# A change to a kernel

A Trainium2 kernel in Tile for eight cores. Each change is traced through the code before it is run; then its result is given, and at the end why.

## The inputs

From the reference program:

~~~python
D_MODEL = 1024
BATCH = 1
SEQ = 512
DEPTH = 1
N_META = 16
FOURIER_GROUPS = 4
FOURIER_GROUP_DIM = 128
FOURIER_WIDTH = FOURIER_GROUPS * FOURIER_GROUP_DIM
CONV_HEADS = 8
CONV_HEAD_DIM = 64
CONV_WIDTH = CONV_HEADS * CONV_HEAD_DIM
CONV_TAPS = 3
N_BRANCHES = 2
D_FF = 2816
RMS_EPS = 1e-6
IN_COLS = FOURIER_WIDTH + 3 * CONV_WIDTH + N_BRANCHES * D_MODEL
DILATED_PATTERNS = ((128, 1), (512, 4), (2048, 16))
N_GROUPS = len(DILATED_PATTERNS)
HEADS_PER_GROUP = 4
N_HEADS_A = N_GROUPS * HEADS_PER_GROUP
HEAD_DIM = 128
QKV_WIDTH = N_HEADS_A * HEAD_DIM
ATTN_OUT = HEADS_PER_GROUP * HEAD_DIM
CONV_DIM = D_MODEL
CONV_WIDTH_2 = 31
FFN_CONV_WIDTH = 3
N_BUCKETS = 32
MAX_DISTANCE = 2048
IN_WIDTH = 3 * QKV_WIDTH + 2 * CONV_DIM + 2 * D_MODEL
LN_EPS = 1e-5
NEG_INF = -1e30
_drawn_inputs = setup_float32
def setup_float32(seed=0):
    out = dict(first_inputs(seed))
    for name, value in second_inputs(seed + 1).items():
        if name != "x":
            out[name + "_2"] = value
    return out
def setup_float32(seed=0):
    import zlib
    import numpy as np
    out = dict(_drawn_inputs(seed))
    spreads = {}
    factors = {'b_gates': 8.0,
     'conv_b_mix': 7.19,
     'g_mix_post': 3.018,
     'g_ffn_pre': 2.872,
     'conv_b_ffn': 5.981,
     'g_ffn_post': 14.79,
     'b_gate_2': 38.48,
     'conv_ln_b_2': 55.926,
     'ffn_conv_b_2': 23.197,
     'rel_bias_2': 3.258,
     'conv_dw_b_2': 31.187,
     'conv_ln_g_2': 23.206,
     'norm_mix_pre_2': 4.672,
     'norm_mix_post_2': 17.342,
     'norm_ffn_pre_2': 4.257,
     'norm_ffn_post_2': 19.8}
    for name, (base, spread) in spreads.items():
        noise = np.random.default_rng([zlib.crc32(name.encode()), seed]).standard_normal(out[name].shape)
        drawn = base * np.exp(spread * noise) if base else spread * noise
        out[name] = __import__('jax').numpy.asarray(drawn.astype(out[name].dtype))
    for name, factor in factors.items():
        out[name] = (out[name] * factor).astype(out[name].dtype)
    return out
def setup_inputs():
    return {k: jnp.asarray(v).astype(jnp.bfloat16) for k, v in setup_float32(0).items()}
~~~

## The kernel

This version passes the check below. Parts that the changes do not touch are left out, as marked.

~~~python
import numpy as np
import ml_dtypes
import concourse.bass as bass
from concourse import mybir
BF = mybir.dt.bfloat16
F32 = mybir.dt.float32
HF = mybir.dt.float16
ALU = mybir.AluOpType
ACTF = mybir.ActivationFunctionType
AX = mybir.AxisListType
ET = mybir.EngineType
D = 1024
L1 = 528
NEG = -1e30
GROUP = [list(range(8))]
def input_shard_spec():
    return {
        "w_down": (None, ("core_a", "core_b", "hbm"), None),
        "w_down_2": (None, ("core_a", "core_b", "hbm"), None),
    }
def _bf(a):
    return np.ascontiguousarray(np.asarray(a, np.float32)).astype(ml_dtypes.bfloat16)
def _dft_tables():
    c = np.arange(128)
    ang = 2 * np.pi * ((c[:, None] * c[None, :]) % 128) / 128
    feat = np.concatenate([np.cos(ang), np.sin(ang)], 1) / np.sqrt(128.0)
    t = np.arange(L1)
    seq = np.zeros((2, L1, 2, 264))
    for hf in range(2):
        tp = (15 + 64 * np.arange(8)[:, None] + 33 * hf + np.arange(33)[None, :]).reshape(-1)
        a = 2 * np.pi * ((t[:, None] * tp[None, :]) % L1) / L1
        seq[hf, :, 0] = np.cos(a) / np.sqrt(L1)
        seq[hf, :, 1] = -np.sin(a) / np.sqrt(L1)
    return feat.astype(np.float16), seq.reshape(2 * L1, 528).astype(np.float16)
def _bucket(dist):
    d = np.maximum(dist, 1).astype(np.float32)
    large = 16 + (np.log(d / np.float32(16)) / np.float32(np.log(2048 / 16)) * np.float32(16)).astype(np.int32)
    large = np.minimum(large, 31)
    return np.where(dist < 16, dist, large)
def _bias_tables():
    dist = 543 - np.arange(800)
    valid = dist >= 0
    b = _bucket(np.maximum(dist, 0))
    onehot = np.zeros((32, 800))
    onehot[b[valid], np.arange(800)[valid]] = 1.0
    mask = np.full((3, 800), NEG)
    mask[0][valid & (dist <= 128)] = 0.0
    mask[1][valid & (dist % 4 == 0)] = 0.0
    mask[2][valid & (dist % 16 == 0)] = 0.0
    return _bf(onehot), _bf(mask)
def kernel(tc, ins, outs):
    nc = tc.nc
    out = outs[0]
    pid = nc.partition_id()
    hf = pid % 2
    g4 = pid // 2
    feat_np, seq_np = _dft_tables()
    onehot_np, mask_np = _bias_tables()
    feat_d = nc.inline_tensor(feat_np, name="feat_tab")
# ... lines 60 to 63 left out
    bvec_d = nc.dram_tensor("bvec_scratch", [3, 768], BF)
    sb = tc.sbuf_pool(name="sb", bufs=1)
    psp = tc.psum_pool(name="ps", bufs=8)
    with sb as P, psp as PS, tc.manual_schedule(engines={ET.Activation, ET.Pool, ET.SP}):
        def T(shape, dt, name, tag=None):
            return P.tile(shape, dt, name=name, tag=tag or name)
        def bank(dt=F32):
            return PS.tile([128, 512 if dt == F32 else 1024], dt, name="bank", tag="bank")
        mm = nc.tensor.matmul
        V = nc.vector
        A = nc.scalar
        G = nc.gpsimd
        def bc(ap, shape):
            return ap.to_broadcast(shape)
        def after(dma, gate):
            tc.add_manual_dep(
                dma.ins, gate.ins.name,
                mybir.DependencyInfo(mybir.DependencyClass.Sync, mybir.DependencyReason.DATA),
                reason="keep prefetch behind the exchange",
            )
        tick = T([128, 8], F32, "tick")
        nticks = [0]
        def mark():
            i = nticks[0]
            nticks[0] += 1
            return G.memset(tick[:, i:i + 1], 0.0)
        def win(base, steps):
            return bass.AP(base.tensor, base.offset, [list(base.ap[0])] + [list(q) for q in steps])
        def r8(name):
            return ins[name][0].rearrange("(k p) -> k p", p=128)
        LNEXP = "natural_log_exp_and_others"
        A.preload_act_table_set(LNEXP)
        idf = T([128, 256], BF, "ident")
        ident = idf[:, 0:128]
# ... lines 98 to 102 left out
        V.memset(eps5[:], 1e-5)
        onesh = T([128, 128], HF, "onesh")
        V.memset(onesh[:], 1.0)
        onesf = T([128, 128], F32, "onesf")
        V.memset(onesf[:], 1.0)
        xt = T([128, 5, D], BF, "xt", "xt")
        x2 = ins["x"][0]
        vg = T([8, 128], BF, "vg")
        nc.scalar.dma_start(out=idf[:], in_=ident_d[:, :])
        nc.scalar.dma_start(out=vg[:], in_=r8("g_mix_pre"))
        nc.sync.dma_start(out=xt[0:16, 4, :], in_=ins["meta_tokens"][:, :])
        for i in range(4):
            nc.sync.dma_start(out=xt[:, i, :], in_=x2[128 * i:128 * i + 128, :])
        def wcols(t, src, off, n):
            return nc.sync.dma_start(
                out=t, in_=src[:, bass.ds(off, n)].rearrange("(k p) n -> p k n", p=128)
            )
        w1 = ins["w_in"][0]
        w1s = {}
        w1t = T([128, 8, 768], BF, "w1t", "w1t")
        w1s = {"u": w1t[:, :, 0:128], "c": w1t[:, :, 128:256], "v": w1t[:, :, 256:384], "b": w1t[:, :, 384:512],
               "g0": w1t[:, :, 512:640], "g1": w1t[:, :, 640:768]}
        feat = T([128, 256], HF, "feat")
        seq = T([128, 5, 2, 264], HF, "seq")
        wcols(w1s["u"], w1, g4 * 128, 128)
        wcols(w1s["c"], w1, g4 * 128 + 512, 128)
        v0 = T([6, 128], BF, "v0")
        for i in range(2):
            nc.scalar.dma_start(out=v0[i:i + 1, :], in_=ins["b_gates"][:, bass.ds(pid * 256 + 128 * i, 128)])
        nc.scalar.dma_start(out=v0[2:5, :], in_=ins["conv_w_mix"][0][:, bass.ds(g4 * 128, 128)])
        nc.scalar.dma_start(out=v0[5:6, :], in_=ins["conv_b_mix"][:, bass.ds(g4 * 128, 128)])
        nc.scalar.dma_start(out=feat[:], in_=feat_d[:, :])
        wcols(w1s["v"], w1, g4 * 128 + 1536, 128)
        wcols(w1s["b"], w1, g4 * 128 + 1024, 128)
        wcols(w1t[:, :, 512:768], w1, pid * 256 + 2048, 256)
        nc.sync.dma_start(
            out=seq[:, 0:4], in_=seq_d[bass.ds(hf * L1, 512), :].rearrange("(i p) (a t) -> p i a t", p=128, a=2)
        )
        nc.sync.dma_start(
            out=seq[0:16, 4], in_=seq_d[bass.ds(hf * L1 + 512, 16), :].rearrange("p (a t) -> p a t", a=2)
        )
        def wfull(src, kt, name, tag, parts=2):
            t = T([128, kt, D], BF, name, tag)
            w = D // parts
            for q in range(parts):
                d = nc.sync.dma_start(out=t[:, :, w * q:w * q + w], in_=src[:, w * q:w * q + w].rearrange("(k p) n -> p k n", p=128))
                if q == 0:
                    first = d
            return t, first
        def wup_load(src, name):
            t = T([128, 8, 2, 352], BF, name, "wup")
            for a in range(2):
                nc.sync.dma_start(
                    out=t[:, :, a, :],
                    in_=src[:, bass.ds(pid * 352 + 2816 * a, 352)].rearrange("(k p) n -> p k n", p=128),
                )
            return t
        def wdown_load(src, name):
            t = T([128, 3, D], BF, name, "wdown")
            d = nc.sync.dma_start(out=t[:, 0:2, :], in_=src[0:256, :].rearrange("(k p) n -> p k n", p=128))
            nc.sync.dma_start(out=t[0:96, 2, :], in_=src[256:352, :])
            return t, d
        wc, _ = wfull(ins["w_conv_out"][0], 4, "wc", "w4b")
        wf, _ = wfull(ins["w_fourier"][0], 4, "wf", "w4a")
        xo = T([66, D], BF, "xo")
        V.memset(xo[64:66, :], 0.0)
        nc.sync.dma_start(out=xo[0:1, :], in_=ins["meta_tokens"][15:16, :])
        nc.sync.dma_start(out=xo[1:65, :], in_=x2[bass.ds(pid * 64, 64), :])
        relb = T([32, 12], BF, "relb")
        nc.sync.dma_start(out=relb[:], in_=ins["rel_bias_2"][:, :])
        onehot = T([32, 768], BF, "onehot", "vt")
        nc.sync.dma_start(out=onehot[:], in_=onehot_d[:, bass.ds(32 - hf * 32, 768)])
        bmask = T([3, 768], BF, "bmask", "qT")
        nc.sync.dma_start(out=bmask[:], in_=bmask_d[:, bass.ds(32 - hf * 32, 768)])
        v1 = T([106, 128], BF, "v1")
        gnames = ["g_mix_post", "g_ffn_pre", "g_ffn_post", "norm_mix_pre_2", "norm_mix_post_2", "norm_ffn_pre_2",
                  "norm_ffn_post_2", "conv_ln_g_2", "conv_ln_b_2"]
        for i, nm in enumerate(gnames):
            nc.sync.dma_start(out=v1[8 * i:8 * i + 8, :], in_=r8(nm))
        nc.sync.dma_start(out=v1[72:103, :], in_=ins["conv_dw_w_2"][0][:, bass.ds(pid * 128, 128)])
        nc.sync.dma_start(out=v1[103:104, :], in_=ins["conv_dw_b_2"][:, bass.ds(pid * 128, 128)])
        for i in range(2):
            nc.sync.dma_start(out=v1[104 + i:105 + i, :], in_=ins["b_gate_2"][:, bass.ds(pid * 256 + 128 * i, 128)])
        v2 = T([16, 352], BF, "v2")
        for b, (wn, bn) in enumerate((("conv_w_ffn", "conv_b_ffn"), ("ffn_conv_w_2", "ffn_conv_b_2"))):
            for a in range(2):
                nc.sync.dma_start(out=v2[8 * b + 4 * a:8 * b + 4 * a + 3, :], in_=ins[wn][0][:, bass.ds(pid * 352 + 2816 * a, 352)])
                nc.sync.dma_start(out=v2[8 * b + 4 * a + 3:8 * b + 4 * a + 4, :], in_=ins[bn][:, bass.ds(pid * 352 + 2816 * a, 352)])
        class Exchange:
            def __init__(self, dsts, mode):
                self.dsts, self.mode, self.n = dsts, mode, 0
                self.incs = {}
            def __enter__(self):
                self.cm = tc.collective(replica_groups=GROUP, shared_outs=list(self.dsts), sems=len(self.dsts))
                self.cc = self.cm.__enter__()
                return self
            def __exit__(self, *e):
                return self.cm.__exit__(*e)
            def send(self, i, src):
                kw = {"rearrange": "R p S f -> S p R f"} if self.mode == "a2a" else {"repeat": "R p f -> S p R f"}
                self.incs[i] = self.cc.remote_dma_broadcast_einops(self.dsts[i], src, remote_sem=self.cc.sems[i], **kw)
            def wait(self, i):
                self.cc.wait_inc(self.cc.sems[i], self.incs[i], acquire=[self.dsts[i]])
        def transpose_vec(src, rows, cols, name):
            ps = bank(BF)
            nc.tensor.transpose(ps[:cols, :rows], src, ident[:rows, :rows])
            t = T([128, rows], F32, name)
            V.tensor_copy(t[:cols, :], ps[:cols, :rows])
            return t
        cg0 = transpose_vec(vg[:], 8, 128, "cg0")
        V.tensor_copy(identh[:], ident)
        ss = T([128, 5], F32, "ss")
        V.memset(ss[:], 1024.0)
        junk = T([128, D], BF, "junk", "fT")
        junk2 = T([128, D], BF, "junk2", "cb")
        hT = T([128, 8, 530], BF, "hT", "big_e")
        V.memset(hT[:, :, 528:530], 0.0)
        for i in (4, 0, 1, 2):
            n = 128 if i < 4 else 16
            A.activation(junk[:n, :], xt[:n, i, :], ACTF.Square, accum_out=ss[:n, i:i + 1])
        V.scalar_tensor_tensor(junk2[:], xt[:, 3, :], 1.0, xt[:, 3, :], ALU.mult, ALU.mult, accum_out=ss[:, 3:4])
        lns = T([128, 5], F32, "lns")
        A.activation(lns[:], ss[:], ACTF.Ln, bias=eps6[:], scale=1.0 / D)
        rst0 = T([128, 5], F32, "rst0")
        A.activation(rst0[:], lns[:], ACTF.Exp, scale=-0.5)
        hTw = T([128, 8, 8, 35], BF, "hTw")
        dg = T([128, 5, 128], F32, "dg", "uacc0")
        for dt in range(8):
            ps = bank(BF)
            for i in (4, 0, 1, 2, 3):
                n = 128 if i < 4 else 16
                col = 0 if i == 4 else 16 + 128 * i
                nc.tensor.transpose(ps[:, col:col + n], xt[:n, i, 128 * dt:128 * dt + 128], ident[:n, :n])
            if dt % 2 == 1:
                A.activation(hT[:, dt, 0:528], ps[:, 0:528], ACTF.Copy, scale=cg0[:, dt:dt + 1])
            else:
                V.tensor_scalar(hT[:, dt, 0:528], ps[:, 0:528], cg0[:, dt:dt + 1], None, ALU.mult)
        for i in range(5):
            n = 128 if i < 4 else 16
            V.tensor_scalar(dg[:n, i, :n], ident[:n, :n], rst0[:n, i:i + 1], None, ALU.mult)
        for k in range(8):
            V.tensor_copy(hTw[:, k], win(hT[:, k, bass.ds(hf * 33 + 14, 483)], [(64, 8), (1, 35)]))
        uT = T([128, L1], HF, "uT", "ubuf0")
        psu = []
        for h in range(2):
            ps = bank()
            for k in range(8):
                mm(ps[:, :264], w1s["u"][:, k, :], hT[:, k, 264 * h:264 * h + 264], start=k == 0, stop=k == 7)
# ... lines 251 to 269 left out
        s1f = T([128, 8, 33], HF, "s1f")
        def cvb(nm, a, n):
            ps = bank()
            w = n * 8
            for k in range(8):
                mm(ps[:, :w], w1s[nm][:, k, :], hTw[:, k, :, a:a + n], start=k == 0, stop=k == 7)
            return ps[:, :w].rearrange("p (s f) -> p s f", s=8)
        pc = cvb("c", 0, 35)
# ... lines 278 to 301 left out
        with Exchange([e1[:], e1f[:]], "a2a") as ex:
# ... lines 303 to 315 left out
            for i in range(5):
                n = 128 if i < 4 else 16
                for a in range(2):
                    mm(psy[:, :264], pq[:n, i, 128 * a:128 * a + 128], seq[:n, i, a, :], start=(i == 0 and a == 0), stop=(i == 4 and a == 1))
            V.tensor_copy(s1f[:], psy[:, :264].rearrange("p (s f) -> p s f", s=8))
            ex.send(1, s1f[:])
            mk = mark()
            ex.wait(0)
            ex.wait(1)
        wo1, dma = wfull(ins["w_out"][0], 8, "wo1", "w8", parts=4)
        after(dma, mk)
        wup1 = wup_load(ins["w_up"][0], "wup1")
        c1 = transpose_vec(v1[:], 106, 128, "c1")
        def gv(name):
            i = gnames.index(name)
            return c1[:, 8 * i:8 * i + 8]
        c2 = T([128, 3, 16], F32, "c2")
        for i, n in enumerate((128, 128, 96)):
            ps = bank(BF)
            nc.tensor.transpose(ps[:n, :16], v2[:, 128 * i:128 * i + n], ident[:16, :16])
            V.tensor_copy(c2[:n, i, :], ps[:n, :16])
        res = T([128, 8, 66], F32, "res", "resA")
        for q in range(2):
            ps = bank(BF)
            for d4 in range(4):
                dt = 4 * q + d4
                nc.tensor.transpose(ps[:, 66 * d4:66 * d4 + 66], xo[:, 128 * dt:128 * dt + 128], ident[:66, :66])
            V.tensor_copy(res[:, 4 * q:4 * q + 4, :], ps[:, :264].rearrange("p (a b) -> p a b", a=4))
        bv = T([3, 768], BF, "bv", "w2cg")
        for h in range(2):
            ps = bank()
            rel3 = win(relb[:, bass.ds(g4, 9)], [(4, 3)])
            mm(ps[:3, :384], rel3, onehot[:, 384 * h:384 * h + 384], start=True, stop=True)
            V.tensor_tensor(bv[:, 384 * h:384 * h + 384], ps[:3, :384], bmask[:, 384 * h:384 * h + 384], ALU.add)
        nc.scalar.dma_start(out=bvec_d[:, :], in_=bv[:])
        KR = {(0, 0): (0, 256), (0, 1): (0, 256), (0, 2): (0, 256), (1, 0): (128, 384), (1, 1): (0, 512), (1, 2): (0, 512)}
        btab = {}
        for (t, g), (k0, kn) in KR.items():
            bt = T([128, kn], BF, "bt%d%d" % (t, g))
            o = 288 - 256 * t + k0
            base = bvec_d[g:g + 1, o:o + 1]
            nc.scalar.dma_start(out=bt[:], in_=bass.AP(base.tensor, base.offset, [[64, 4], [1, 32], [1, kn]]))
            btab[t, g] = bt
        def stat(sq, n, eps, name):
            ps = bank()
            for k in range(8):
                mm(ps[:, :n], onesh[:], sq[:, k, :], start=k == 0, stop=k == 7)
            st = T([128, n], F32, name + "s", "std%d" % n)
            A.activation(st[:], ps[:, :n], ACTF.Ln, bias=eps[:], scale=1.0 / D)
            rs = T([128, n], F32, name + "r", "rstd%d" % n)
            A.activation(rs[:], st[:], ACTF.Exp, scale=-0.5)
            return rs
        def post_norm_add(halves, n, gpost, res_in, name):
            sq = T([128, 8, n], HF, name + "sq", "sq")
            t1 = T([128, 8, n], F32, name + "t1", "tC")
            for h in range(2):
                A.activation(sq[:, 4 * h:4 * h + 4, :], halves[h], ACTF.Square)
                V.tensor_tensor(t1[:, 4 * h:4 * h + 4, :], halves[h], bc(gpost[:, 4 * h:4 * h + 4].unsqueeze(2), [128, 4, n]), ALU.mult)
            rs = stat(sq, n, eps6, name)
            new = T([128, 8, n], F32, name + "res", {"n1": "resB", "n3": "resA", "n5": "resB", "n7": "resA"}[name])
            for h in range(2):
                sl = slice(4 * h, 4 * h + 4)
                V.tensor_tensor(t1[:, sl], t1[:, sl], bc(rs[:].unsqueeze(1), [128, 4, n]), ALU.mult)
                V.tensor_tensor(new[:, sl], t1[:, sl], res_in[:, sl], ALU.add)
            return new
        def pre_norm(r, n, gpre, ex, dst, name):
            sq = T([128, 8, n], HF, name + "sq", "sq")
            hg = T([128, 8, n], F32, name + "hg", "tD")
            for h in range(2):
                sl = slice(4 * h, 4 * h + 4)
                A.activation(sq[:, sl], r[:, sl], ACTF.Square)
                G.tensor_tensor(hg[:, sl], r[:, sl], bc(gpre[:, sl].unsqueeze(2), [128, 4, n]), ALU.mult)
            rs = stat(sq, n, eps6, name)
            m = n // 2
            for q in range(2):
                V.tensor_tensor(dst[:, q], hg[:, :, m * q:m * q + m], bc(rs[:, m * q:m * q + m].unsqueeze(1), [128, 8, m]), ALU.mult)
                ex.send(q, dst[:, q].rearrange("p k f -> p (k f)"))
        def tok_mm(w, kts, rhs, n):
            halves = []
            for h in range(2):
                ps = bank()
                for d4 in range(4):
                    dt = 4 * h + d4
                    for k in range(kts):
                        mm(ps[:, n * d4:n * d4 + n], w[:, k, 128 * dt:128 * dt + 128], rhs(k), start=k == 0, stop=k == kts - 1)
                halves.append(ps[:, :4 * n].rearrange("p (a b) -> p a b", a=4))
            return halves
        def gather_pieces(t):
            return [t[:, q].rearrange("p r k f -> p r (k f)") for q in range(2)]
# ... lines 405 to 409 left out
        def gview(e, lo, n, branch, h):
            return e[:, 4 * branch + 2 * h:4 * branch + 2 * h + 2, lo:lo + 2 * n].rearrange("p r (a f) -> p r a f", a=2)
        def pairs(ap):
            return ap.rearrange("p (r a) f -> p r a f", a=2)
# ... lines 414 to 423 left out
        e2 = T([128, 2, 8, 8, 33], HF, "e2", "big_e")
# ... lines 425 to 430 left out
        wdn1, dma = wdown_load(ins["w_down"][0], "wdn1")
        after(dma, mk)
        w2 = ins["w_in_2"][0]
        w2k = T([128, 8, 3, 128], BF, "w2k")
        w2v = T([128, 8, 3, 128], BF, "w2v")
        w2r = {nm: T([128, 8, 128], BF, "w2" + nm) for nm in ("cv", "cg")}
        w2g = T([128, 8, 256], BF, "w2g")
        w2q = T([128, 8, 3, 128], BF, "w2q", "w4b")
        for nm, off in (("cg", 5632), ("cv", 4608)):
            wcols(w2r[nm][:], w2, pid * 128 + off, 128)
        wcols(w2g[:], w2, pid * 256 + 6656, 256)
        for t, base in ((w2k, 1536), (w2q, 0)):
            for g in range(3):
                wcols(t[:, :, g, :], w2, g4 * 128 + (base + 512 * g), 128)
        NP, ND = 12, 14
        diag = T([128, NP, 128], BF, "diag", "w1t")
        for k in range(NP):
            G.tensor_scalar(diag[:, k, :], ident[:], c1[:, 72 + k:73 + k], 0.0, ALU.mult, ALU.add)
        def ffn(wup, wdn, e, evac, blk, name):
            n = e.shape[-1]
            fT = T([128, 3, 512], HF, name + "f", "fT")
            msz = (128, 128, 96)
            bufs = {}
            def up(i, q):
                m = msz[i]
                for a in range(2):
                    if q == 0:
                        bufs[i, a] = T([128, 514], HF, name + "buf%d%d" % (i, a), "ubuf%d" % (2 * (i % 2) + a))
                    ps = bank()
                    for k in range(8):
                        mm(ps[:m, :8 * n], wup[:, k, a, 128 * i:128 * i + m], e[:, q, :, k, :], start=k == 0, stop=k == 7)
                    evac(bufs[i, a], ps, m, q)
            def finish(i):
                m = msz[i]
                accs = []
                for a in range(2):
                    buf = bufs[i, a]
                    cc = c2[:, i, 8 * blk + 4 * a:8 * blk + 4 * a + 4]
                    ac = T([128, 512], F32, name + "acc%d%d" % (i, a), "uacc%d" % (2 * (i % 2) + a))
                    G.tensor_scalar(ac[:m, :], buf[:m, 0:512], cc[:m, 0:1], cc[:m, 3:4], ALU.mult, ALU.add)
                    V.scalar_tensor_tensor(ac[:m, :], buf[:m, 1:513], cc[:m, 1:2], ac[:m, :], ALU.mult, ALU.add)
                    V.scalar_tensor_tensor(ac[:m, :], buf[:m, 2:514], cc[:m, 2:3], ac[:m, :], ALU.mult, ALU.add)
                    accs.append(ac)
                ge = T([128, 512], HF, name + "ge%d" % i, "ge%d" % (i % 2))
                A.activation(ge[:m, :], accs[0][:m, :], ACTF.Gelu_apprx_tanh)
                V.tensor_tensor(fT[:m, i, :], ge[:m, :], accs[1][:m, :], ALU.mult)
            up(0, 0)
            up(1, 0)
# ... lines 479 to 509 left out
            return halves, mk
        def evac1(buf, ps, m, q):
            v = ps[:m, :264].rearrange("p (s f) -> p s f", s=8)
            o = buf[:m, 1:513].rearrange("p (s f) -> p s f", s=8)
            if q == 0:
                A.activation(o[:, :, 0:32], v[:, :, 1:33], ACTF.Copy)
                V.tensor_copy(buf[:m, 0:1], v[:, 0, 0:1])
            else:
                A.activation(o[:, :, 32:64], v[:, :, 0:32], ACTF.Copy)
                V.memset(buf[:m, 513:514], 0.0)
        def evac2(buf, ps, m, q):
            v = ps[:m, :256].rearrange("p (s f) -> p s f", s=8)
            A.activation(buf[:m, 2:514].rearrange("p (s f) -> p s f", s=8)[:, :, 32 * q:32 * q + 32], v, ACTF.Copy)
            if q == 0:
                V.memset(buf[:m, 0:2], 0.0)
        f1, mk = ffn(wup1, wdn1, e2, evac1, 0, "f1")
        for g in range(3):
            d = wcols(w2v[:, :, g, :], w2, g4 * 128 + (3072 + 512 * g), 128)
            if g == 0:
                after(d, mk)
        r2 = post_norm_add(f1, 64, gv("g_ffn_post"), r1[:, :, 1:65], "n3")
        h3 = T([128, 2, 8, 32], HF, "h3", "hs")
        e4 = T([128, 2, 8, 8, 32], HF, "e4", "big_e")
        with Exchange(gather_pieces(e4), "ag") as ex:
            pre_norm(r2, 64, gv("norm_mix_pre_2"), ex, h3, "n4")
            mk = mark()
# ... lines 536 to 540 left out
        wat, _ = wfull(ins["w_attn_out_2"][0], 4, "wat", "w4a")
        wo2, _ = wfull(ins["w_out_2"][0], 8, "wo2", "w8")
        wup2 = wup_load(ins["w_up_2"][0], "wup2")
        wdn2, _ = wdown_load(ins["w_down_2"][0], "wdn2")
        def proj(w, rhs, n=512):
            ps = bank()
            for k in range(8):
                mm(ps[:, :n], w(k), rhs(k), start=k == 0, stop=k == 7)
            return ps
# ... lines 550 to 553 left out
        cb = T([128, 542], HF, "cb")
        V.memset(cb[:, 0:30], 0.0)
        for q in range(2):
            pg = proj(lambda k: w2r["cg"][:, k, :], lambda k: e4[:, q, :, k, :], 256)
            pvv = proj(lambda k: w2r["cv"][:, k, :], lambda k: e4[:, q, :, k, :], 256)
            A.activation(sg[:, 256 * q:256 * q + 256], pg[:, :256], ACTF.Sigmoid)
            V.tensor_tensor(cb[:, 30:542].rearrange("p (s a f) -> p s a f", s=8, a=2)[:, :, q, :],
                            sg[:, 256 * q:256 * q + 256].rearrange("p (s f) -> p s f", s=8),
                            pvv[:, :256].rearrange("p (s f) -> p s f", s=8), ALU.mult)
        for i in range(2):
            ps = proj(lambda k: w2g[:, k, 128 * i:128 * i + 128], full)
            A.activation(s5[:, :, 64 + 64 * i:128 + 64 * i], ps[:, :].rearrange("p (s f) -> p s f", s=8), ACTF.Sigmoid,
                         bias=c1[:, 104 + i:105 + i])
        A.preload_act_table_set(LNEXP)
        hq = T([128, 8, 8, 32], HF, "hq", "hTw")
        V.tensor_copy(hq[:], win(e4[:, bass.ds(hf, 1)], [(256, 8), (32, 8), (1, 32)]))
        h3T = T([128, 8, 8, 64], HF, "h3T", "big_r")
        for q in range(2):
            A.activation(h3T[:, :, :, 32 * q:32 * q + 32].rearrange("p k r f -> p r k f"), e4[:, q], ACTF.Copy)
        accD = T([128, 512], F32, "accD", "uacc1")
        accP = T([128, 512], F32, "accP", "uacc2")
        tapw = lambda k: c1[:, 72 + k:73 + k]
        k0 = NP + ND
        tmpP = T([128, 512], F32, "tmpP", "uacc3")
        G.tensor_scalar(accP[:], cb[:, k0:k0 + 512], tapw(k0), 0.0, ALU.mult, ALU.add)
        for k in range(k0 + 1, 31):
            G.tensor_scalar(tmpP[:], cb[:, k:k + 512], tapw(k), 0.0, ALU.mult, ALU.add)
            G.tensor_tensor(accP[:], accP[:], tmpP[:], ALU.add)
        V.tensor_scalar(accD[:], cb[:, NP:NP + 512], tapw(NP), c1[:, 103:104], ALU.mult, ALU.add)
        dtaps = list(range(NP + 1, NP + ND))
        def dve_taps(n):
            for _ in range(n):
                if dtaps:
                    k = dtaps.pop(0)
                    V.scalar_tensor_tensor(accD[:], cb[:, k:k + 512], tapw(k), accD[:], ALU.mult, ALU.add)
        kT = T([128, 3, 512], HF, "kT")
        qT = T([128, 3, 256], HF, "qT")
        vt = T([128, 4, 384], HF, "vt")
        for g in range(3):
            dve_taps(3)
            ps = proj(lambda k: w2k[:, k, g, :], full)
            A.activation(kT[:, g, :], ps[:, :], ACTF.Copy)
            ps = proj(lambda k: w2q[:, k, g, :], lambda k: hq[:, :, k, :], 256)
            A.activation(qT[:, g, :], ps[:, :256], ACTF.Copy, scale=float(128 ** -0.5))
        for i in range(4):
            ps = bank()
            for k in range(8):
                mm(ps[:, :384], h3T[:, k, 2 * i:2 * i + 2, :].rearrange("p r f -> p (r f)"), w2v[:, k].rearrange("p g n -> p (g n)"), start=k == 0, stop=k == 7)
            A.activation(vt[:, i, :], ps[:, :384], ACTF.Copy)
            dve_taps(1)
        dve_taps(31)
        ptt = T([128, 2, 11, 128], HF, "ptt", "seq")
        sc = {}
        def scores(t):
            banks = []
            mxs = T([128, 3], F32, "mxs%d" % t)
            for g in range(3):
                k0, kn = KR[t, g]
                ps = bank()
                mm(ps[:, :kn], flip[:], btab[t, g][:], start=True, stop=False)
                mm(ps[:, :kn], qT[:, g, 128 * t:128 * t + 128], kT[:, g, k0:k0 + kn], start=False, stop=True)
                V.reduce_max(mxs[:, g:g + 1], ps[:, :kn], AX.X)
                banks.append(ps)
            ngm = T([128, 1], F32, "ngm%d" % t)
            V.tensor_reduce(ngm[:], mxs[:], AX.X, ALU.max, negate=True)
            sums = T([128, 3], F32, "sums%d" % t)
            prs = []
            for g in range(3):
                k0, kn = KR[t, g]
                pr = T([128, 512], HF, "pr%d%d" % (t, g), "pr%d" % g)
                A.activation(pr[:, :kn], banks[g][:, :kn], ACTF.Exp, bias=ngm[:], accum_out=sums[:, g:g + 1])
                prs.append(pr)
            den = T([128, 1], F32, "den%d" % t)
            V.reduce_sum(den[:], sums[:], AX.X)
            rden = T([128, 1], F32, "rden%d" % t)
            V.reciprocal(rden[:], den[:])
            sc[t] = (prs, rden)
        def trans(t):
            prs, rden = sc[t]
            tiles = []
            for g in range(3):
                k0, kn = KR[t, g]
                pst = bank(HF)
                nk = kn // 128
                for b in range(nk):
                    nc.tensor.transpose(pst[:, 128 * b:128 * b + 128], prs[g][:, 128 * b:128 * b + 128], identh[:])
                V.tensor_copy(ptt[:, t, len(tiles):len(tiles) + nk, :], pst[:, :kn].rearrange("p (a b) -> p a b", a=nk))
                for b in range(nk):
                    tiles.append((g, k0 // 128 + b))
            return tiles
        obs = {}
        def pvmm(t, tiles):
            po = bank()
            for i, (g, kb) in enumerate(tiles):
                mm(po[:, :128], ptt[:, t, i, :], vt[:, kb, 128 * g:128 * g + 128], start=i == 0, stop=i == len(tiles) - 1)
            ob = T([128, 128], HF, "ob%d" % t)
            V.tensor_scalar(ob[:], po[:, :128], sc[t][1][:], None, ALU.mult)
            obs[t] = ob
        def outt(t):
            pot = bank(HF)
            nc.tensor.transpose(pot[:, :128], obs[t][:], identh[:])
            V.tensor_copy(s5o[:, 4 * t:4 * t + 4, :], pot[:, :128].rearrange("p (s f) -> p s f", s=4))
        psc = bank()
        for k in range(NP):
            mm(psc[:, :], diag[:, k, :], cb[:, k:k + 512], start=k == 0, stop=k == NP - 1)
        V.tensor_tensor(accD[:], accD[:], psc[:, :], ALU.add)
        V.tensor_tensor(s5[:, :, 0:64], accD[:].rearrange("p (s f) -> p s f", s=8), accP[:].rearrange("p (s f) -> p s f", s=8), ALU.add)
        e5 = T([128, 8, 192], HF, "e5", "e1")
        e5o = T([128, 8, 32], HF, "e5o", "e1f")
        with Exchange([e5[:]], "a2a") as ex:
            ex.send(0, s5[:])
            ex.wait(0)
        scores(0)
        scores(1)
        tl0 = trans(0)
        pvmm(0, tl0)
        craw = e5[:, :, 0:64]
        psm = bank()
        for k in range(8):
            mm(psm[:, :64], onesh[:], craw[:, k, :], start=k == 0, stop=k == 7)
        mean = T([128, 64], F32, "mean")
        A.activation(mean[:], psm[:, :64], ACTF.Copy, scale=1.0 / D)
        xc = T([128, 8, 64], F32, "xc", "tA")
        V.tensor_tensor(xc[:], craw, bc(mean[:].unsqueeze(1), [128, 8, 64]), ALU.subtract)
# ... lines 678 to 703 left out
        for h in range(2):
            sl = slice(4 * h, 4 * h + 4)
            V.tensor_tensor(pairs(ma2[:, sl, :]), gview(e5, 64, 64, 0, h), pairs(ya2[h]), ALU.mult)
            V.tensor_tensor(mg2[:, sl, :], ma2[:, sl, :], mb2[:, sl, :], ALU.add)
        mx2 = tok_mm(wo2, 8, lambda k: mg2[:, k, :], 64)
        r3 = post_norm_add(mx2, 64, gv("norm_mix_post_2"), r2[:], "n5")
        h4 = T([128, 2, 8, 32], HF, "h4", "hs")
        e6 = T([128, 2, 8, 8, 32], HF, "e6", "big_e")
        with Exchange(gather_pieces(e6), "ag") as ex:
            pre_norm(r3, 64, gv("norm_ffn_pre_2"), ex, h4, "n6")
            A.preload_act_table_set("gelu_apprx_tanh_and_others")
            ex.wait(0)
            ex.wait(1)
        f2, _ = ffn(wup2, wdn2, e6, evac2, 1, "f2")
        r4 = post_norm_add(f2, 64, gv("norm_ffn_post_2"), r3[:], "n7")
        rb = T([128, 8, 64], BF, "rb")
        fin = T([64, D], BF, "fin", "xo")
        ef = T([64, 2, 8, 512], BF, "ef", "w8")
        with Exchange([ef[:, 0], ef[:, 1]], "ag") as ex:
            for h in range(2):
                A.activation(rb[:, 4 * h:4 * h + 4], r4[:, 4 * h:4 * h + 4], ACTF.Copy)
                ps = bank(BF)
                for d4 in range(4):
                    nc.tensor.transpose(ps[:64, 128 * d4:128 * d4 + 128], rb[:, 4 * h + d4, :], ident[:])
# ... lines 728 to 734 left out
~~~

## The check

Each version is built for the chip and then run in the instruction-level simulator with its race detector on. The run must end, and the outputs must be finite and agree with the reference within bounds. A version can fail by a data race, a semaphore race, a deadlock, NaN or inf, wrong values, a read of memory that it has not written, or a refusal by the build. The simulator fills memory that was never written with NaN and refuses most reads of bytes that still belong to an earlier tile. Tile gives a tile its slot at its first write; tiles of one tag take their slots in the order in which the code first writes them, while other ready work may be reordered; a deadlock over slots is found when the kernel is built. The race detector takes semaphore waits and drains, with what follows from them, as order. Queue order serves between TensorE's matmuls and transposes, except in the row-tile case below; on another engine it does not order a compute instruction's write after an earlier compute instruction's read, whatever the distance. It also counts as data races, when nothing orders them, two engines on one PSUM bank and 32-partition quadrant, reads included; two matmuls from different row tiles of one tiling mode into one bank and quadrant; and two Pool instructions in which different Q7 cores both read or both write the same 16 partitions, the cores being counted from each operand's start partition. A wait on an engine's compute instruction covers its earlier compute instructions. Most reads of SBUF or PSUM bytes last written under another tensor's name are refused, padding included.

## Change 1, to the kernel above

~~~diff
--- before.py
+++ after.py
@@ -105,14 +105,20 @@
         V.memset(onesh[:], 1.0)
         onesf = T([128, 128], F32, "onesf")
         V.memset(onesf[:], 1.0)
+        def warm(src, n, cols):
+            ps = bank()
+            for _ in range(n):
+                mm(ps[:, :cols], onesh[:], src, start=True, stop=True)
         xt = T([128, 5, D], BF, "xt", "xt")
         x2 = ins["x"][0]
         vg = T([8, 128], BF, "vg")
         nc.scalar.dma_start(out=idf[:], in_=ident_d[:, :])
-        nc.scalar.dma_start(out=vg[:], in_=r8("g_mix_pre"))
-        nc.sync.dma_start(out=xt[0:16, 4, :], in_=ins["meta_tokens"][:, :])
-        for i in range(4):
+        nc.sync.dma_start(out=xt[:, 0, :], in_=x2[0:128, :])
+        nc.scalar.dma_start(out=xt[0:16, 4, :], in_=ins["meta_tokens"][:, :])
+        for i in range(1, 4):
             nc.sync.dma_start(out=xt[:, i, :], in_=x2[128 * i:128 * i + 128, :])
+        G.dma_start(out=vg[:], in_=r8("g_mix_pre"))
+        warm(win(onesh[:], [(0, 4), (1, 128)]), 8, 512)
         def wcols(t, src, off, n):
             return nc.sync.dma_start(
                 out=t, in_=src[:, bass.ds(off, n)].rearrange("(k p) n -> p k n", p=128)
@@ -127,20 +133,19 @@
         wcols(w1s["u"], w1, g4 * 128, 128)
         wcols(w1s["c"], w1, g4 * 128 + 512, 128)
         v0 = T([6, 128], BF, "v0")
-        for i in range(2):
-            nc.scalar.dma_start(out=v0[i:i + 1, :], in_=ins["b_gates"][:, bass.ds(pid * 256 + 128 * i, 128)])
-        nc.scalar.dma_start(out=v0[2:5, :], in_=ins["conv_w_mix"][0][:, bass.ds(g4 * 128, 128)])
-        nc.scalar.dma_start(out=v0[5:6, :], in_=ins["conv_b_mix"][:, bass.ds(g4 * 128, 128)])
-        nc.scalar.dma_start(out=feat[:], in_=feat_d[:, :])
+        G.dma_start(out=v0[0:2, :], in_=ins["b_gates"][0, bass.ds(pid * 256, 256)].rearrange("(a p) -> a p", p=128))
+        G.dma_start(out=v0[2:5, :], in_=ins["conv_w_mix"][0][:, bass.ds(g4 * 128, 128)])
+        G.dma_start(out=v0[5:6, :], in_=ins["conv_b_mix"][:, bass.ds(g4 * 128, 128)])
+        G.dma_start(out=feat[:], in_=feat_d[:, :])
         wcols(w1s["v"], w1, g4 * 128 + 1536, 128)
         wcols(w1s["b"], w1, g4 * 128 + 1024, 128)
-        wcols(w1t[:, :, 512:768], w1, pid * 256 + 2048, 256)
         nc.sync.dma_start(
             out=seq[:, 0:4], in_=seq_d[bass.ds(hf * L1, 512), :].rearrange("(i p) (a t) -> p i a t", p=128, a=2)
         )
         nc.sync.dma_start(
             out=seq[0:16, 4], in_=seq_d[bass.ds(hf * L1 + 512, 16), :].rearrange("p (a t) -> p a t", a=2)
         )
+        wcols(w1t[:, :, 512:768], w1, pid * 256 + 2048, 256)
         def wfull(src, kt, name, tag, parts=2):
             t = T([128, kt, D], BF, name, tag)
             w = D // parts
@@ -163,31 +168,32 @@
             nc.sync.dma_start(out=t[0:96, 2, :], in_=src[256:352, :])
             return t, d
         wc, _ = wfull(ins["w_conv_out"][0], 4, "wc", "w4b")
-        wf, _ = wfull(ins["w_fourier"][0], 4, "wf", "w4a")
         xo = T([66, D], BF, "xo")
         V.memset(xo[64:66, :], 0.0)
         nc.sync.dma_start(out=xo[0:1, :], in_=ins["meta_tokens"][15:16, :])
         nc.sync.dma_start(out=xo[1:65, :], in_=x2[bass.ds(pid * 64, 64), :])
+        wf, _ = wfull(ins["w_fourier"][0], 4, "wf", "w4a")
         relb = T([32, 12], BF, "relb")
         nc.sync.dma_start(out=relb[:], in_=ins["rel_bias_2"][:, :])
         onehot = T([32, 768], BF, "onehot", "vt")
         nc.sync.dma_start(out=onehot[:], in_=onehot_d[:, bass.ds(32 - hf * 32, 768)])
         bmask = T([3, 768], BF, "bmask", "qT")
         nc.sync.dma_start(out=bmask[:], in_=bmask_d[:, bass.ds(32 - hf * 32, 768)])
-        v1 = T([106, 128], BF, "v1")
         gnames = ["g_mix_post", "g_ffn_pre", "g_ffn_post", "norm_mix_pre_2", "norm_mix_post_2", "norm_ffn_pre_2",
                   "norm_ffn_post_2", "conv_ln_g_2", "conv_ln_b_2"]
-        for i, nm in enumerate(gnames):
-            nc.sync.dma_start(out=v1[8 * i:8 * i + 8, :], in_=r8(nm))
-        nc.sync.dma_start(out=v1[72:103, :], in_=ins["conv_dw_w_2"][0][:, bass.ds(pid * 128, 128)])
-        nc.sync.dma_start(out=v1[103:104, :], in_=ins["conv_dw_b_2"][:, bass.ds(pid * 128, 128)])
-        for i in range(2):
-            nc.sync.dma_start(out=v1[104 + i:105 + i, :], in_=ins["b_gate_2"][:, bass.ds(pid * 256 + 128 * i, 128)])
-        v2 = T([16, 352], BF, "v2")
-        for b, (wn, bn) in enumerate((("conv_w_ffn", "conv_b_ffn"), ("ffn_conv_w_2", "ffn_conv_b_2"))):
+        v1a = T([24, 128], BF, "v1a")
+        v1b = T([82, 128], BF, "v1b")
+        for i in range(3):
+            G.dma_start(out=v1a[8 * i:8 * i + 8, :], in_=r8(gnames[i]))
+        def convvec(wn, bn, name):
+            v = T([8, 352], BF, name)
+            w = ins[wn][0][:, bass.ds(pid * 352, 3168)]
             for a in range(2):
-                nc.sync.dma_start(out=v2[8 * b + 4 * a:8 * b + 4 * a + 3, :], in_=ins[wn][0][:, bass.ds(pid * 352 + 2816 * a, 352)])
-                nc.sync.dma_start(out=v2[8 * b + 4 * a + 3:8 * b + 4 * a + 4, :], in_=ins[bn][:, bass.ds(pid * 352 + 2816 * a, 352)])
+                G.dma_start(out=v[3 * a:3 * a + 3, :], in_=w[:, 2816 * a:2816 * a + 352])
+            b = ins[bn][0, bass.ds(pid * 352, 3168)]
+            G.dma_start(out=v[6:8, :], in_=bass.AP(b.tensor, b.offset, [[2816, 2], [1, 352]]))
+            return v
+        v2a = convvec("conv_w_ffn", "conv_b_ffn", "v2a")
         class Exchange:
             def __init__(self, dsts, mode):
                 self.dsts, self.mode, self.n = dsts, mode, 0
@@ -217,26 +223,27 @@
         junk2 = T([128, D], BF, "junk2", "cb")
         hT = T([128, 8, 530], BF, "hT", "big_e")
         V.memset(hT[:, :, 528:530], 0.0)
-        for i in (4, 0, 1, 2):
+        for i in (4, 0, 1, 3):
             n = 128 if i < 4 else 16
             A.activation(junk[:n, :], xt[:n, i, :], ACTF.Square, accum_out=ss[:n, i:i + 1])
-        V.scalar_tensor_tensor(junk2[:], xt[:, 3, :], 1.0, xt[:, 3, :], ALU.mult, ALU.mult, accum_out=ss[:, 3:4])
+        V.scalar_tensor_tensor(junk2[:], xt[:, 2, :], 1.0, xt[:, 2, :], ALU.mult, ALU.mult, accum_out=ss[:, 2:3])
         lns = T([128, 5], F32, "lns")
         A.activation(lns[:], ss[:], ACTF.Ln, bias=eps6[:], scale=1.0 / D)
         rst0 = T([128, 5], F32, "rst0")
         A.activation(rst0[:], lns[:], ACTF.Exp, scale=-0.5)
         hTw = T([128, 8, 8, 35], BF, "hTw")
         dg = T([128, 5, 128], F32, "dg", "uacc0")
+        pst8 = [bank(BF) for _ in range(8)]
+        for i in (4, 0, 1, 2, 3):
+            n = 128 if i < 4 else 16
+            col = 0 if i == 4 else 16 + 128 * i
+            for dt in range(8):
+                nc.tensor.transpose(pst8[dt][:, col:col + n], xt[:n, i, 128 * dt:128 * dt + 128], ident[:n, :n])
         for dt in range(8):
-            ps = bank(BF)
-            for i in (4, 0, 1, 2, 3):
-                n = 128 if i < 4 else 16
-                col = 0 if i == 4 else 16 + 128 * i
-                nc.tensor.transpose(ps[:, col:col + n], xt[:n, i, 128 * dt:128 * dt + 128], ident[:n, :n])
-            if dt % 2 == 1:
-                A.activation(hT[:, dt, 0:528], ps[:, 0:528], ACTF.Copy, scale=cg0[:, dt:dt + 1])
+            if dt in (2, 5, 7):
+                A.activation(hT[:, dt, 0:528], pst8[dt][:, 0:528], ACTF.Copy, scale=cg0[:, dt:dt + 1])
             else:
-                V.tensor_scalar(hT[:, dt, 0:528], ps[:, 0:528], cg0[:, dt:dt + 1], None, ALU.mult)
+                V.tensor_scalar(hT[:, dt, 0:528], pst8[dt][:, 0:528], cg0[:, dt:dt + 1], None, ALU.mult)
         for i in range(5):
             n = 128 if i < 4 else 16
             V.tensor_scalar(dg[:n, i, :n], ident[:n, :n], rst0[:n, i:i + 1], None, ALU.mult)
@@ -325,15 +332,29 @@
         wo1, dma = wfull(ins["w_out"][0], 8, "wo1", "w8", parts=4)
         after(dma, mk)
         wup1 = wup_load(ins["w_up"][0], "wup1")
-        c1 = transpose_vec(v1[:], 106, 128, "c1")
+        for i in range(3, 9):
+            G.dma_start(out=v1b[8 * i - 24:8 * i - 16, :], in_=r8(gnames[i]))
+        G.dma_start(out=v1b[48:79, :], in_=ins["conv_dw_w_2"][0][:, bass.ds(pid * 128, 128)])
+        G.dma_start(out=v1b[79:80, :], in_=ins["conv_dw_b_2"][:, bass.ds(pid * 128, 128)])
+        G.dma_start(out=v1b[80:82, :], in_=ins["b_gate_2"][0, bass.ds(pid * 256, 256)].rearrange("(a p) -> a p", p=128))
+        v2b = convvec("ffn_conv_w_2", "ffn_conv_b_2", "v2b")
+        c1a = transpose_vec(v1a[:], 24, 128, "c1a")
+        c1b = []
         def gv(name):
             i = gnames.index(name)
-            return c1[:, 8 * i:8 * i + 8]
-        c2 = T([128, 3, 16], F32, "c2")
-        for i, n in enumerate((128, 128, 96)):
-            ps = bank(BF)
-            nc.tensor.transpose(ps[:n, :16], v2[:, 128 * i:128 * i + n], ident[:16, :16])
-            V.tensor_copy(c2[:n, i, :], ps[:n, :16])
+            return c1a[:, 8 * i:8 * i + 8] if i < 3 else c1b[0][:, 8 * i - 24:8 * i - 16]
+        msz = (128, 128, 96)
+        def ffn_vecs(v, name):
+            c = T([128, 3, 8], F32, name)
+            for i, n in enumerate(msz):
+                ps = bank(BF)
+                nc.tensor.transpose(ps[:n, :8], v[:, 128 * i:128 * i + n], ident[:8, :8])
+                V.tensor_copy(c[:n, i, :], ps[:n, :8])
+            dgf = T([96, 6, 96], HF, name + "dg")
+            for j in range(6):
+                V.tensor_scalar(dgf[:, j, :], ident[:96, :96], c[:96, 2, j:j + 1], None, ALU.mult)
+            return c, dgf
+        c2a, dga = ffn_vecs(v2a, "c2a")
         res = T([128, 8, 66], F32, "res", "resA")
         for q in range(2):
             ps = bank(BF)
@@ -341,21 +362,12 @@
                 dt = 4 * q + d4
                 nc.tensor.transpose(ps[:, 66 * d4:66 * d4 + 66], xo[:, 128 * dt:128 * dt + 128], ident[:66, :66])
             V.tensor_copy(res[:, 4 * q:4 * q + 4, :], ps[:, :264].rearrange("p (a b) -> p a b", a=4))
-        bv = T([3, 768], BF, "bv", "w2cg")
+        bv = T([3, 768], BF, "bv")
         for h in range(2):
             ps = bank()
             rel3 = win(relb[:, bass.ds(g4, 9)], [(4, 3)])
             mm(ps[:3, :384], rel3, onehot[:, 384 * h:384 * h + 384], start=True, stop=True)
             V.tensor_tensor(bv[:, 384 * h:384 * h + 384], ps[:3, :384], bmask[:, 384 * h:384 * h + 384], ALU.add)
-        nc.scalar.dma_start(out=bvec_d[:, :], in_=bv[:])
-        KR = {(0, 0): (0, 256), (0, 1): (0, 256), (0, 2): (0, 256), (1, 0): (128, 384), (1, 1): (0, 512), (1, 2): (0, 512)}
-        btab = {}
-        for (t, g), (k0, kn) in KR.items():
-            bt = T([128, kn], BF, "bt%d%d" % (t, g))
-            o = 288 - 256 * t + k0
-            base = bvec_d[g:g + 1, o:o + 1]
-            nc.scalar.dma_start(out=bt[:], in_=bass.AP(base.tensor, base.offset, [[64, 4], [1, 32], [1, kn]]))
-            btab[t, g] = bt
         def stat(sq, n, eps, name):
             ps = bank()
             for k in range(8):
@@ -442,14 +454,25 @@
         for t, base in ((w2k, 1536), (w2q, 0)):
             for g in range(3):
                 wcols(t[:, :, g, :], w2, g4 * 128 + (base + 512 * g), 128)
-        NP, ND = 12, 14
+        nc.sync.dma_start(out=bvec_d[:, :], in_=bv[:])
+        KR = {(0, 0): (0, 256), (0, 1): (0, 256), (0, 2): (0, 256), (1, 0): (128, 384), (1, 1): (0, 512), (1, 2): (0, 512)}
+        btab = {}
+        for (t, g), (k0, kn) in KR.items():
+            bt = T([128, kn], BF, "bt%d%d" % (t, g))
+            o = 288 - 256 * t + k0
+            base = bvec_d[g:g + 1, o:o + 1]
+            nc.sync.dma_start(out=bt[:], in_=bass.AP(base.tensor, base.offset, [[64, 4], [1, 32], [1, kn]]))
+            btab[t, g] = bt
+        NP, ND = 12, 12
+        c1b.append(transpose_vec(v1b[:], 82, 128, "c1b"))
+        c2b, dgb = ffn_vecs(v2b, "c2b")
+        tapw = lambda k: c1b[0][:, 48 + k:49 + k]
         diag = T([128, NP, 128], BF, "diag", "w1t")
         for k in range(NP):
-            G.tensor_scalar(diag[:, k, :], ident[:], c1[:, 72 + k:73 + k], 0.0, ALU.mult, ALU.add)
-        def ffn(wup, wdn, e, evac, blk, name):
+            G.tensor_scalar(diag[:, k, :], ident[:], tapw(k), 0.0, ALU.mult, ALU.add)
+        def ffn(wup, wdn, e, evac, cvec, dgf, name):
             n = e.shape[-1]
             fT = T([128, 3, 512], HF, name + "f", "fT")
-            msz = (128, 128, 96)
             bufs = {}
             def up(i, q):
                 m = msz[i]
@@ -462,14 +485,25 @@
                     evac(bufs[i, a], ps, m, q)
             def finish(i):
                 m = msz[i]
+                if i == 2:
+                    pcs = []
+                    for a in range(2):
+                        pc = bank()
+                        for j in range(3):
+                            mm(pc[:m, :512], dgf[:m, 3 * a + j, :m], bufs[i, a][:m, j:j + 512], start=j == 0, stop=j == 2)
+                        pcs.append(pc)
+                    ge = T([128, 512], HF, name + "ge%d" % i, "ge%d" % (i % 2))
+                    A.activation(ge[:m, :], pcs[0][:m, :], ACTF.Gelu_apprx_tanh, bias=cvec[:m, i, 6:7])
+                    V.scalar_tensor_tensor(fT[:m, i, :], pcs[1][:m, :], cvec[:m, i, 7:8], ge[:m, :], ALU.add, ALU.mult)
+                    return
                 accs = []
                 for a in range(2):
                     buf = bufs[i, a]
-                    cc = c2[:, i, 8 * blk + 4 * a:8 * blk + 4 * a + 4]
+                    cc = cvec[:, i, :]
                     ac = T([128, 512], F32, name + "acc%d%d" % (i, a), "uacc%d" % (2 * (i % 2) + a))
-                    G.tensor_scalar(ac[:m, :], buf[:m, 0:512], cc[:m, 0:1], cc[:m, 3:4], ALU.mult, ALU.add)
-                    V.scalar_tensor_tensor(ac[:m, :], buf[:m, 1:513], cc[:m, 1:2], ac[:m, :], ALU.mult, ALU.add)
-                    V.scalar_tensor_tensor(ac[:m, :], buf[:m, 2:514], cc[:m, 2:3], ac[:m, :], ALU.mult, ALU.add)
+                    G.tensor_scalar(ac[:m, :], buf[:m, 0:512], cc[:m, 3 * a:3 * a + 1], cc[:m, 6 + a:7 + a], ALU.mult, ALU.add)
+                    V.scalar_tensor_tensor(ac[:m, :], buf[:m, 1:513], cc[:m, 3 * a + 1:3 * a + 2], ac[:m, :], ALU.mult, ALU.add)
+                    V.scalar_tensor_tensor(ac[:m, :], buf[:m, 2:514], cc[:m, 3 * a + 2:3 * a + 3], ac[:m, :], ALU.mult, ALU.add)
                     accs.append(ac)
                 ge = T([128, 512], HF, name + "ge%d" % i, "ge%d" % (i % 2))
                 A.activation(ge[:m, :], accs[0][:m, :], ACTF.Gelu_apprx_tanh)
@@ -522,7 +556,7 @@
             A.activation(buf[:m, 2:514].rearrange("p (s f) -> p s f", s=8)[:, :, 32 * q:32 * q + 32], v, ACTF.Copy)
             if q == 0:
                 V.memset(buf[:m, 0:2], 0.0)
-        f1, mk = ffn(wup1, wdn1, e2, evac1, 0, "f1")
+        f1, mk = ffn(wup1, wdn1, e2, evac1, c2a, dga, "f1")
         for g in range(3):
             d = wcols(w2v[:, :, g, :], w2, g4 * 128 + (3072 + 512 * g), 128)
             if g == 0:
@@ -563,23 +597,22 @@
         for i in range(2):
             ps = proj(lambda k: w2g[:, k, 128 * i:128 * i + 128], full)
             A.activation(s5[:, :, 64 + 64 * i:128 + 64 * i], ps[:, :].rearrange("p (s f) -> p s f", s=8), ACTF.Sigmoid,
-                         bias=c1[:, 104 + i:105 + i])
+                         bias=c1b[0][:, 80 + i:81 + i])
         A.preload_act_table_set(LNEXP)
         hq = T([128, 8, 8, 32], HF, "hq", "hTw")
         V.tensor_copy(hq[:], win(e4[:, bass.ds(hf, 1)], [(256, 8), (32, 8), (1, 32)]))
         h3T = T([128, 8, 8, 64], HF, "h3T", "big_r")
         for q in range(2):
-            A.activation(h3T[:, :, :, 32 * q:32 * q + 32].rearrange("p k r f -> p r k f"), e4[:, q], ACTF.Copy)
+            V.tensor_copy(h3T[:, :, :, 32 * q:32 * q + 32].rearrange("p k r f -> p r k f"), e4[:, q])
         accD = T([128, 512], F32, "accD", "uacc1")
         accP = T([128, 512], F32, "accP", "uacc2")
-        tapw = lambda k: c1[:, 72 + k:73 + k]
         k0 = NP + ND
         tmpP = T([128, 512], F32, "tmpP", "uacc3")
         G.tensor_scalar(accP[:], cb[:, k0:k0 + 512], tapw(k0), 0.0, ALU.mult, ALU.add)
         for k in range(k0 + 1, 31):
             G.tensor_scalar(tmpP[:], cb[:, k:k + 512], tapw(k), 0.0, ALU.mult, ALU.add)
             G.tensor_tensor(accP[:], accP[:], tmpP[:], ALU.add)
-        V.tensor_scalar(accD[:], cb[:, NP:NP + 512], tapw(NP), c1[:, 103:104], ALU.mult, ALU.add)
+        V.tensor_scalar(accD[:], cb[:, NP:NP + 512], tapw(NP), c1b[0][:, 79:80], ALU.mult, ALU.add)
         dtaps = list(range(NP + 1, NP + ND))
         def dve_taps(n):
             for _ in range(n):
@@ -590,17 +623,11 @@
         qT = T([128, 3, 256], HF, "qT")
         vt = T([128, 4, 384], HF, "vt")
         for g in range(3):
-            dve_taps(3)
+            dve_taps(4)
             ps = proj(lambda k: w2k[:, k, g, :], full)
             A.activation(kT[:, g, :], ps[:, :], ACTF.Copy)
             ps = proj(lambda k: w2q[:, k, g, :], lambda k: hq[:, :, k, :], 256)
             A.activation(qT[:, g, :], ps[:, :256], ACTF.Copy, scale=float(128 ** -0.5))
-        for i in range(4):
-            ps = bank()
-            for k in range(8):
-                mm(ps[:, :384], h3T[:, k, 2 * i:2 * i + 2, :].rearrange("p r f -> p (r f)"), w2v[:, k].rearrange("p g n -> p (g n)"), start=k == 0, stop=k == 7)
-            A.activation(vt[:, i, :], ps[:, :384], ACTF.Copy)
-            dve_taps(1)
         dve_taps(31)
         ptt = T([128, 2, 11, 128], HF, "ptt", "seq")
         sc = {}
@@ -653,6 +680,8 @@
             pot = bank(HF)
             nc.tensor.transpose(pot[:, :128], obs[t][:], identh[:])
             V.tensor_copy(s5o[:, 4 * t:4 * t + 4, :], pot[:, :128].rearrange("p (s f) -> p s f", s=4))
+        scores(0)
+        scores(1)
         psc = bank()
         for k in range(NP):
             mm(psc[:, :], diag[:, k, :], cb[:, k:k + 512], start=k == 0, stop=k == NP - 1)
@@ -663,8 +692,11 @@
         with Exchange([e5[:]], "a2a") as ex:
             ex.send(0, s5[:])
             ex.wait(0)
-        scores(0)
-        scores(1)
+        for i in range(4):
+            ps = bank()
+            for k in range(8):
+                mm(ps[:, :384], h3T[:, k, 2 * i:2 * i + 2, :].rearrange("p r f -> p (r f)"), w2v[:, k].rearrange("p g n -> p (g n)"), start=k == 0, stop=k == 7)
+            A.activation(vt[:, i, :], ps[:, :384], ACTF.Copy)
         tl0 = trans(0)
         pvmm(0, tl0)
         craw = e5[:, :, 0:64]
@@ -714,7 +746,7 @@
             A.preload_act_table_set("gelu_apprx_tanh_and_others")
             ex.wait(0)
             ex.wait(1)
-        f2, _ = ffn(wup2, wdn2, e6, evac2, 1, "f2")
+        f2, _ = ffn(wup2, wdn2, e6, evac2, c2b, dgb, "f2")
         r4 = post_norm_add(f2, 64, gv("norm_ffn_post_2"), r3[:], "n7")
         rb = T([128, 8, 64], BF, "rb")
         fin = T([64, D], BF, "fin", "xo")
~~~

### Trace

1. Hunks in order.
 - `warm`: one bank, 8 matmuls. `xt`, `vg`, `v0`, `feat` loads change queue; `w1t[:, :, 512:768]` and `wf` loads move later.
 - `v1` splits into `v1a` [24,128] and `v1b` [82,128]; `v2` into `v2a` and `v2b`, [8,352] each.
 - The square of `xt[:, 2]` moves to VectorE, that of `xt[:, 3]` to ScalarE. Input transposes hold eight banks, `pst8`.
 - `c1`/`c2` become `c1a`, `c1b`, `c2a`, `c2b`; diagonal tiles `dga`, `dgb` [96,6,96] are new.
 - `bv` gets its own tag; the `bvec_d` store and `btab` loads move to SP.
 - `ND` is 12. `ffn` block i=2 convolves on TensorE in two banks.
 - `h3T` copies go to VectorE; both `scores` calls precede `psc`; `vt` matmuls follow the e5 exchange.

2. Warm matmuls. The moving AP is `[(0, 4), (1, 128)]`, 512 columns, one 2 KiB fp32 bank. `V.memset(onesh[:], 1.0)` precedes it. A stationary 128×128 of ones gives 128.0 everywhere. Nothing reads the bank, so its slot frees after the eighth matmul. All eight are TensorE writes from one row tile.

3. Small loads. `v0[0:2]` gets elements pid*256..+255, two rows of 128, as the two old DMAs did. For `convvec`, pid=7 gives 2464+3168=5632, exactly two halves of 2816. Slice a=1 begins at pid*352+2816. The bias AP `[[2816, 2], [1, 352]]` ends at 2816+352=3168. Rows: taps a=0 in 0..2, taps a=1 in 3..5, biases in 6..7; all eight are written. These are BF to BF, so no cast, and direct copies are legal from Pool.

4. `v1b` rows: i=3..8 write 0..47, depthwise taps 48..78, its bias 79, gate biases 80..81: 82 rows, no gap. `gv` for i=8 reads `8 * i - 24`=40..47. `tapw(30)` reads column 78, `c1b[0][:, 79:80]` the bias, `80 + i` the gates. Could `gv` index the empty `c1b`? Printed calls before the append would be to names with i<3; the first printed call beyond that is `gv("norm_mix_pre_2")`, after `c1b.append(...)`. Other uses in unprinted lines are not judged.

5. Squares. ScalarE fills `ss` columns 4, 0, 1, 3; VectorE fills 2. All five are complete before `Ln` reads `ss[:]`, because Tile draws those edges. Rows 16..127 of column 4 keep the 1024 memset.

6. `pst8`. Can eight simultaneous banks starve? First writes come in order: warm, cg0, pst8[0..7]. Warm frees on its own; cg0 frees at `V.tensor_copy(t[:cols, :], ...)`, which needs only `vg` and `ident`. The last pst8 bank therefore gets a slot. With i=4 columns 0..15 are written, with i=3 columns 400..527, so the read of `0:528` is covered. ScalarE takes dt 2, 5, 7 after its `Exp`, which needs `ss` and no bank. The `psu` banks follow these evacuations. No cycle here, and Tile serialises engines on a bank.

7. Diagonals. `dgf[:, j, :]` is ident times `c[:96, 2, j]`, for j=0..5, with `c[:96, 2]` written by `V.tensor_copy(c[:n, i, :], ...)` at n=96. In `finish(2)` the matmul takes `dgf[:m, 3 * a + j, :m]` and `bufs[i, a][:m, j:j + 512]`; j=2 ends at 514, the buffer's width. evac1 writes column 0, columns 1..512 through both q, and 513; evac2 writes 0..1 and 2..513. No unwritten byte is read.
 The sum is tap0·buf[0:]+tap1·buf[1:]+tap2·buf[2:], the old formula. Bias 6 enters through Gelu's bias, bias 7 by `ALU.add` before the multiply by `ge`. VectorE has one PSUM tensor input (`pcs[1]`) and one SBUF one (`ge`); the Trainium skill's PSUM page allows at most one from PSUM. Output is SBUF. fp16 rounding of taps is small. When `finish(2)` is called is in left-out lines; its two banks release through ScalarE and VectorE without needing a later bank.

8. Bias table. `bv` is written by VectorE, then stored and reloaded on SP. Does the same queue stand in for an order? The Trainium skill (DMA page) says two DMAs on a queue are not ordered; the order must be a semaphore wait, which Tile derives from the `bvec_d` write and reads. SP now waits for `bv` behind the w2 loads; `bv` needs `relb`, `onehot`, `bmask`, all issued earlier on SP. `w2q` waits for `wc` to be released, and `wc` use does not need a bias table. `scores` is the first reader of `btab`.

9. Pool. Diag ops wait on `c1b`, whose `v1b` DMAs were issued earlier on Pool. Tap counts: diag 0..11, VectorE 12..23, Pool 24..30; 12+12+7=31. `dve_taps(4)` three times drains the 11 remaining. `accP`/`tmpP` ops all start at partition 0, so each core keeps its own partitions.

10. Scores moved before the exchange. Tags `pr0..pr2` have one slot. ScalarE is in manual order: Exp(t=0) three times, Exp(t=1) three times, then four `vt` copies. Exp(1, g=0) needs `pr00` released, and its last reader is the transpose in `trans(0)`, now written after the `vt` matmuls. Does this close a cycle over banks?
 First-write order on `bank`: six score banks, `psc`, four `vt` banks, three `pst`. While Exp(1,0) waits, the t=0 banks have been released by Exp(0,·), so three score banks are held. `psc` is released by `V.tensor_tensor(accD[:], accD[:], psc[:, :], ALU.add)`. The four `vt` banks are held, their ScalarE copies being behind Exp(1,·). Held: 3+4=7 of 8.

11. The eighth slot goes to `pst` for g=0. Its transposes read `pr00` and `identh`; VectorE copies it to `ptt` and frees it. `pr00` is then free and Exp(1,0) runs; the slot serves g=1 and g=2 likewise. `ptt` is in tag `seq`, whose reads ended long before. VectorE and TensorE are outside `manual_schedule`, so they may run this while ScalarE waits. `trans(0)` needs neither `vt` nor e5. One more held bank would have closed the cycle; the count leaves exactly one.

12. Does the exchange close it instead? `s5[:, :, 0:64]` needs `accD` and `accP`, neither downstream of Exp(1). The `vt` matmuls read `h3T` and `w2v`; `vt` takes the `onehot` slot, last read by the `bv` matmuls. `pvmm(0)` reads `vt` after its copies, and those run after Exp(1,·), already freed. LNEXP stays active over the exps; the moved copies use Copy, which every set holds.

13. `h3T` on VectorE: both sides have three free dims, r, k, f, of 8, 8, 32; SBUF both sides, legal. The two q fill all 64 columns.

14. Space. Growth is `bv` 1536 B, diagonals 2304 B, extra vectors about 960 B, near 4.8 KB per partition. The total cannot be formed from the printed tiles.

15. Weighing. No printed index, operand or ordering fails. The riskiest new access is the bank demand of `vt` ahead of `trans(0)`: 3+4 held of 8, closed by `V.tensor_tensor(accD[:], accD[:], psc[:, :], ALU.add)` freeing the eighth for `pst`. The remaining doubts are a slot deadlock at build there and the unformed space total. The forecast is a pass.

Verdict before the run: it passes the check (chance of passing: 72 in 100).

### Result

The version passed the check.

## Why change 1 passed

A near version deadlocked:

~~~text
concourse.bass_interp.DeadlockException: Deadlock detected!
Tile w2cg_699 (needed by I-702, InstDMACopy from kernel.py::123) is waiting for a slot of tag 'w2cg' (without tag= or offset=, a tile's tag is its name) of pool 'sb' (bufs=1); all of that tag's slots are held by bv_488.
If the tiles on a line above must be live at the same time, raise bufs= for their tag or give some of them another tag.
Core 0, ins I-703, InstDMACopy from kernel.py::123 deadlocked waiting for instruction I-702, InstDMACopy from kernel.py::123 to start in instruction I-703
[cut]
~~~

From that version to this one:

~~~diff
--- before.py
+++ after.py
@@ -363,5 +363,5 @@
                 nc.tensor.transpose(ps[:, 66 * d4:66 * d4 + 66], xo[:, 128 * dt:128 * dt + 128], ident[:66, :66])
             V.tensor_copy(res[:, 4 * q:4 * q + 4, :], ps[:, :264].rearrange("p (a b) -> p a b", a=4))
-        bv = T([3, 768], BF, "bv", "w2cg")
+        bv = T([3, 768], BF, "bv")
         for h in range(2):
             ps = bank()
~~~

The easiest place to break is the move of the `bvec_d` store. `bv` has one reader, `nc.sync.dma_start(out=bvec_d[:, :], in_=bv[:])`, and it now stands on SP after the loop `for nm, off in (("cg", 5632), ("cv", 4608))`. `manual_schedule` names `ET.SP`, so SP keeps the written order.

In the near version `bv` carries tag `"w2cg"` in a pool with `bufs=1`. That is the tag `w2r["cg"]` gets from its name, `"w2" + nm`. The w2cg load needs the slot `bv` holds; `bv` gives it up only after the store; the store stands behind the load. The message names the first half: `w2cg_699`, needed by the DMA copy I-702, waits on slots "held by bv_488", and I-703 waits for I-702. The printed part does not name the store; that it is the blocked release is read from the code.

`bv = T([3, 768], BF, "bv")` gives `bv` its own slot, so the load never waits for the store. In the kernel before the change the shared tag was safe because the store was `nc.scalar.dma_start(...)`: ScalarE released `bv` without SP passing the load.

The deciding rule, one slot per tag held until the last reader, comes from the code and the message. Tile finds this deadlock while building, so nothing reaches a chip.

The trace in hindsight. The forecast was right. The slot counts were also sound: 3+4=7 of 8 banks, taps 12+12+7=31, and growth 1536+2304+960=4800 bytes.

The place shown by the near version was not closed, though. Step 1 records that `bv` "gets its own tag", and step 8 sees that the store sits "behind the w2 loads", but no step joins them through `w2cg`. Step 8 tested whether the inputs of `bv` arrive and whether the `w2q` load can get the slot of `wc`, but not whether the `w2cg` load can get its own slot, and step 15 ranked the banks as the main risk.

The pass settles the bank and space doubts for the build. Step 4 and step 7 left uses in unprinted lines open; the run shows no failure there.

To carry over. When the last reader of a tile moves to a manually ordered queue, check that no earlier instruction on that queue first writes a tile that takes the slot of the same single-slot tag after it, default name tags included.
